# A change to a kernel

A Trainium2 kernel in Tile for eight cores. Each change is traced through the code before it is run; then its result is given, and at the end why.

## The inputs

From the reference program:

~~~python
D_MODEL = 1024
BATCH = 1
SEQ = 1024
DEPTH = 1
POOL_WIDTH = 512
POOL_WINDOWS = (2, 4, 8, 16)
N_POOL_GROUPS = len(POOL_WINDOWS)
POOL_GROUP = POOL_WIDTH // N_POOL_GROUPS
N_Q_HEADS = 8
N_KV_HEADS = 2
HEAD_DIM = 64
Q_GROUP = N_Q_HEADS // N_KV_HEADS
Q_WIDTH = N_Q_HEADS * HEAD_DIM
KV_WIDTH = N_KV_HEADS * HEAD_DIM
WINDOW = 128
BLOCK = 128
N_BRANCHES = 2
IN_WIDTH = POOL_WIDTH + Q_WIDTH + 2 * KV_WIDTH + N_BRANCHES * D_MODEL
D_FF = ((8 * D_MODEL + 3 * 256 - 1) // (3 * 256)) * 256
EPS = 1e-6
kernel_name = "hybrid_pool_swa_gated_encoder"
_drawn_inputs = setup_float32
def setup_float32(seed: int = 0) -> dict:
    key = jax.random.key(0)
    ks = jax.random.split(key, 16)
    f32 = jnp.float32
    def dense(k, shape, fan_in):
        return jax.random.normal(k, shape, f32) * (fan_in ** -0.5)
    def gain(k, shape):
        return 1.0 + 0.05 * jax.random.normal(k, shape, f32)
    return {
        "x": jax.random.normal(ks[0], (BATCH, SEQ, D_MODEL), f32),
        "norm_mix": gain(ks[1], (DEPTH, D_MODEL)),
        "w_in": dense(ks[2], (DEPTH, D_MODEL, IN_WIDTH), D_MODEL),
        "w_pool_group": dense(ks[3], (DEPTH, N_POOL_GROUPS, POOL_GROUP, POOL_GROUP), POOL_GROUP),
        "pool_scale": gain(ks[4], (DEPTH, POOL_WIDTH)),
        "sink": 0.5 * jax.random.normal(ks[5], (DEPTH, N_Q_HEADS), f32),
        "w_pool_branch": dense(ks[6], (DEPTH, POOL_WIDTH, D_MODEL), POOL_WIDTH),
        "w_attn_branch": dense(ks[7], (DEPTH, Q_WIDTH, D_MODEL), Q_WIDTH),
        "w_out": dense(ks[8], (DEPTH, D_MODEL, D_MODEL), D_MODEL),
        "norm_ffn": gain(ks[9], (DEPTH, D_MODEL)),
        "w_ffn_gate": dense(ks[10], (DEPTH, D_MODEL, D_FF), D_MODEL),
        "w_ffn_up": dense(ks[11], (DEPTH, D_MODEL, D_FF), D_MODEL),
        "w_ffn_down": dense(ks[12], (DEPTH, D_FF, D_MODEL), D_FF),
        "norm_final": gain(ks[13], (D_MODEL,)),
    }
def setup_float32(seed=0):
    import zlib
    import numpy as np
    out = dict(_drawn_inputs(seed))
    spreads = {}
    factors = {'sink': 8.0}
    for name, (base, spread) in spreads.items():
        noise = np.random.default_rng([zlib.crc32(name.encode()), seed]).standard_normal(out[name].shape)
        drawn = base * np.exp(spread * noise) if base else spread * noise
        out[name] = __import__('jax').numpy.asarray(drawn.astype(out[name].dtype))
    for name, factor in factors.items():
        out[name] = (out[name] * factor).astype(out[name].dtype)
    return out
def setup_inputs():
    return {k: jnp.asarray(v).astype(jnp.bfloat16) for k, v in setup_float32(0).items()}
~~~

## The kernel

This version passes the check below.

~~~python
import numpy as np
import ml_dtypes
import concourse.bass as bass
import concourse.tile as tile
from concourse import mybir
from concourse.libnrt import (
    PhysicalAddress,
    get_dma_mask_from_physical,
    logical_to_physical_core_id,
)
from concourse.kernels.custom_comms.operand import DstId, remote_transfer
from concourse.masks import make_identity
BF = mybir.dt.bfloat16
F32 = mybir.dt.float32
ACT = mybir.ActivationFunctionType
ALU = mybir.AluOpType
NODE = 128
EPS = 1e-6
NEG = -1.0e30
def input_shard_spec():
    h = "hbm"
    return {
        "w_pool_group": (None, h, None, None),
        "pool_scale": (None, h),
        "sink": (None, h),
        "w_pool_branch": (None, None, h),
        "w_attn_branch": (None, None, h),
        "w_out": (None, h, None),
        "w_ffn_gate": (None, None, h),
        "w_ffn_up": (None, None, h),
    }
def dist_table():
    out = np.zeros((8, 128, 2, 384), np.float32)
    a = np.arange(128)[:, None]
    c = np.arange(384)[None, :]
    ad = np.abs(a - c + 128)
    for r in range(8):
        for i in range(2):
            kpos = (r // 2 * 2 + i - 1) * 128 + c
            ok = (ad <= 128) & (kpos >= 0) & (kpos < 1024)
            out[r, :, i, :] = np.where(ok, -ad * 2.0 ** (-4 * (r % 2)), NEG)
    return out.astype(ml_dtypes.bfloat16)
def pool_tables():
    win = (2, 4, 8, 16)
    main = np.zeros((8, 128, 2, 2, 256), np.float32)
    halo = np.zeros((8, 32, 2, 256), np.float32)
    for r in range(8):
        pair, par = r // 2, r % 2
        for g in range(2):
            w = win[2 * par + g]
            for tl in range(256):
                t = 256 * pair + tl
                lo, hi = max(t - w // 2, 0), min(t + w // 2, 1024)
                for s in range(lo, hi):
                    sl = s - 256 * pair
                    v = 1.0 / (hi - lo) - (1.0 if s == t else 0.0)
                    if 0 <= sl < 256:
                        main[r, sl % 128, sl // 128, g, tl] = v
                    elif sl < 0:
                        halo[r, sl + 16, g, tl] = v
                    else:
                        halo[r, sl - 256 + 16, g, tl] = v
    return main.astype(ml_dtypes.bfloat16), halo.astype(ml_dtypes.bfloat16)
def order_table():
    out = np.zeros((2, 128, 128), np.float32)
    a = np.arange(128)
    for par in range(2):
        out[par, (a + 64 * par) % 128, a] = 1.0
    return out.astype(ml_dtypes.bfloat16)
def _phys(arm, rank):
    chip = arm.logical - arm.logical % 8
    return logical_to_physical_core_id(chip + rank, arm.node_id_4 & 1, trn_type="TRN2")
def kernel(tc, ins, outs):
    nc = tc.nc
    out = outs[0]
    x = ins["x"][0].rearrange("(b p) d -> b p d", p=128)
    w_in = ins["w_in"][0].rearrange("(ko p) n -> p ko n", p=128)
    from contextlib import ExitStack
    with ExitStack() as es:
        sb = es.enter_context(tc.sbuf_pool(name="sb", bufs=1))
        work = es.enter_context(tc.sbuf_pool(name="work", bufs=2))
        junk = es.enter_context(tc.sbuf_pool(name="junk", bufs=1))
        pp = es.enter_context(tc.tile_pool(name="pp", bufs=8, space=bass.MemoryType.PSUM))
        es.enter_context(tc.manual_schedule())
        mixes = ExitStack()
        scp = mixes.enter_context(tc.sbuf_pool(name="scp", bufs=8))
        mx = mixes.enter_context(tc.sbuf_pool(name="mx", bufs=1))
        def ps(shape, dt=F32):
            return pp.tile(shape, dt, tag="ps", name="ps")
        kv_r = sb.tile([128, 2, 192], BF, name="kv_r")
        zh = sb.tile([32, 256], BF, name="zh")
        pool_r = sb.tile([128, 2, 256], BF, name="pool_r")
        attn_r = [sb.tile([128, 2, 128], BF, name=f"attn_r{i}") for i in range(2)]
        o_r = [sb.tile([128, 512], BF, name=f"o_r{i}") for i in range(4)]
        act_r = sb.tile([128, 11, 64], BF, name="act_r")
        f_r = sb.tile([128, 512], BF, name="f_r")
        chunks = [(0, 0, 64, 2), (1, 0, 32, 4), (1, 32, 32, 4)]
        gatl = [nc.dram_tensor(f"gatl{c}", (8, R, 1024), BF, kind="Internal") for c, (_, _, R, _) in enumerate(chunks)]
        xs = [sb.tile([128, 1024], BF, name=f"xs{i}") for i in range(2)]
        grow = sb.tile([8, 128], BF, name="grow")
        grow2 = sb.tile([10, 128], BF, name="grow2")
        wq = mx.tile([128, 8, 256], BF, name="wq")
        wkv = mx.tile([128, 8, 128], BF, name="wkv")
        for arm in tc.SwitchCoreId([mybir.EngineType.SP], n=NODE):
            r = arm.logical % 8
            b0 = r // 2 * 2
            q0 = 512 + r % 2 * 256
            k0 = 1024 + r % 2 * 64
            nc.sync.dma_start(xs[0][:], x[b0])
            nc.sync.dma_start(grow[:], ins["norm_mix"][0].rearrange("(ko p) -> ko p", p=128))
            nc.sync.dma_start(xs[1][:], x[b0 + 1])
            for k in (slice(0, 4), slice(4, 8)):
                nc.sync.dma_start(wq[:, k, :], w_in[:, k, q0 : q0 + 256])
            nc.sync.dma_start(wkv[:, :, 0:64], w_in[:, :, k0 : k0 + 64])
            nc.sync.dma_start(wkv[:, :, 64:128], w_in[:, :, k0 + 128 : k0 + 192])
        nc.sync.dma_start(grow2[0:8, :], ins["norm_ffn"][0].rearrange("(ko p) -> ko p", p=128))
        nc.sync.dma_start(grow2[8:10, :], ins["pool_scale"][0].rearrange("(g p) -> g p", p=128))
        pid = nc.sync.partition_id()
        par = pid % 2
        H = (slice(0, 512), slice(512, 1024))
        queue = []
        loads = []
        def after(ins_, name):
            tc.add_manual_dep(
                ins_,
                name,
                mybir.DependencyInfo(mybir.DependencyClass.Sync, mybir.DependencyReason.DATA),
                reason="short load queue",
            )
        def load(dst, src, cap=4, counts=2):
            d = nc.sync.dma_start(dst, src)
            if cap and len(queue) >= 2 * cap:
                after(d.ins, queue[-2 * cap])
            queue.extend([d.ins.name] * counts)
            return d.ins
        def load_k(dst, src, n, step, cap=4):
            for k in range(0, n, step):
                e = min(n, k + step)
                loads.append(load(dst[:, k:e, :], src[:, k:e, :], cap))
        ms = sb.tile([128, 2, 2], F32, name="ms")
        gain1 = sb.tile([128, 8], F32, name="gain1")
        cols = sb.tile([128, 10], F32, name="cols")
        gain2, pscale = cols[:, 0:8], cols[:, 8:10]
        cc = es.enter_context(
            tc.collective(
                replica_groups=[list(range(8))],
                shared_outs=[t[:] for t in (kv_r, zh, pool_r, *attn_r, *o_r, act_r, f_r)] + [t[:, :, :] for t in gatl],
                sems=16 + 1,
            )
        )
        def swap(slot, dst, src, expected=2500):
            sem = cc.sems[slot]
            for arm in tc.SwitchCoreId([mybir.EngineType.Pool], n=NODE):
                pa = PhysicalAddress.from_phys(arm.pa.phys ^ 1)
                cc.remote_dma_fused(
                    [
                        remote_transfer(
                            dst_ids=[DstId(rid=pa.rid, pnc=pa.pnc)],
                            dma_engine_mask=0xFFFF,
                            remote_sem=sem.sem,
                            src=src,
                            dst=dst,
                        )
                    ],
                    local_sem=cc.sems[12],
                )
                if slot != 16:
                    cc.wait_inc(cc.sems[12], 16, acquire_for_writing=[src])
            cc.wait_inc(sem, 16, acquire=[dst], expected_ns=expected)
        def to_neighbors(slot, left, right, whole, expected=2500):
            for arm in tc.SwitchCoreId([mybir.EngineType.Pool], n=2 * NODE):
                r = arm.logical % 8
                ends = []
                for step, (src, dst) in ((6, left), (2, right)):
                    there = _phys(arm, (r + step) % 8)
                    ends.append((there, get_dma_mask_from_physical(_phys(arm, r), there), src, dst))
                few = min(range(2), key=lambda e: bin(ends[e][1]).count("1"))
                masks = [m & ~ends[few][1] if e != few else m for e, (_, m, _, _) in enumerate(ends)]
                assert all(bin(m).count("1") == 8 for m in masks)
                cc.remote_dma_fused(
                    [
                        remote_transfer(
                            dst_ids=[DstId(rid=pa.rid, pnc=pa.pnc)],
                            dma_engine_mask=m,
                            remote_sem=cc.sems[slot].sem,
                            src=src,
                            dst=dst,
                        )
                        for m, (there, _, src, dst) in zip(masks, ends)
                        for pa in [PhysicalAddress.from_phys(there)]
                    ],
                    local_sem=cc.sems[12],
                )
                cc.wait_inc(cc.sems[12], 16, acquire_for_writing=[left[0], right[0]])
            cc.wait_inc(cc.sems[slot], 16, acquire=[whole], expected_ns=expected)
        warm = sb.tile([128, 512], BF, tag="gfl0", name="warm")
        nc.vector.memset(warm[:], 0.0)
        ident = sb.tile([128, 128], BF, name="ident")
        make_identity(nc, ident[:])
        neg_half = sb.tile([128, 1], F32, name="neg_half")
        nc.vector.memset(neg_half[:], -0.5)
        eps = sb.tile([128, 2], F32, name="eps")
        nc.vector.memset(eps[:, 0:1], 0.0)
        nc.vector.memset(eps[:, 1:2], EPS)
        qsc = sb.tile([128, 2], F32, name="qsc")
        for a in range(2):
            for m in range(2):
                nc.vector.memset(qsc[a * 64 : a * 64 + 64, m : m + 1], 0.125 * 2.0 ** (2 * m + a + 1))
        nc.vector.memset(ms[:, :, 0:1], EPS)
        identf = sb.tile([128, 128], F32, name="identf")
        nc.vector.tensor_copy(identf[:], ident[:])
        onesf = sb.tile([128, 128], F32, name="onesf")
        nc.vector.memset(onesf[:], 1.0)
        pw_ = ps([128, 512])
        for _ in range(5):
            nc.tensor.matmul(pw_[:], warm[:, 0:128], warm[:], start=True, stop=True)
        d_tab = nc.inline_tensor(dist_table(), name="d_tab")
        mm_np, mh_np = pool_tables()
        mm_tab = nc.inline_tensor(mm_np, name="mm_tab")
        mh_tab = nc.inline_tensor(mh_np, name="mh_tab")
        sinkb = sb.tile([128, 4], BF, name="sinkb")
        load(sinkb[:], ins["sink"][0:1, :].to_broadcast([128, 4]), 0)
        wz = mx.tile([128, 8, 256], BF, name="wz")
        load_k(wz, w_in[:, :, bass.ds(par * 256, 256)], 8, 4, 0)
        d_sb = mx.tile([128, 2, 384], BF, name="d_sb")
        load(d_sb[:], d_tab[bass.ds(pid, 1)].rearrange("o p i k -> p (o i) k"), 0)
        mh_sb = mx.tile([32, 2, 256], BF, name="mh_sb")
        load(mh_sb[:], mh_tab[bass.ds(pid, 1)].rearrange("o p g t -> p (o g) t"), 0)
        wgrp = sb.tile([128, 2, 128], BF, name="wgrp")
        load(wgrp[:], ins["w_pool_group"][0].rearrange("g c d -> c g d"), 0)
        wg = [mx.tile([128, 8, 512], BF, name=f"wg{b}") for b in range(2)]
        load_k(wg[0], w_in[:, :, bass.ds(par * 512 + 1280, 512)], 8, 2, 0)
        held0 = loads[-4]
        mm_sb = mx.tile([128, 2, 2, 256], BF, name="mm_sb")
        load(mm_sb[:], mm_tab[bass.ds(pid, 1)].rearrange("o p s g t -> p (o s) g t"))
        load_k(wg[1], w_in[:, :, bass.ds(par * 512 + 2304, 512)], 8, 2)
        wbr = [sb.tile([128, 4, 512], BF, name=f"wbr{b}") for b in range(2)]
        for b, n in enumerate(("w_pool_branch", "w_attn_branch")):
            src = ins[n][0].rearrange("(h ko p) n -> h p ko n", p=128, ko=2)
            load(wbr[b][:, 0:2, :], src[bass.ds(par, 1)].rearrange("o p k n -> p (o k) n"))
            load(wbr[b][:, 2:4, :], src[bass.ds(1 - par, 1)].rearrange("o p k n -> p (o k) n"))
        wo = sb.tile([128, 4, 1024], BF, name="wo")
        wos = ins["w_out"][0].rearrange("(ko p) n -> p ko n", p=128)
        for k in range(4):
            for n in H:
                load(wo[:, k, n], wos[:, k, n], 4, 1)
        order = sb.tile([128, 128], BF, name="order")
        order_tab = nc.inline_tensor(order_table(), name="order_tab")
        load(order[:], order_tab[bass.ds(par, 1)].rearrange("o p n -> p (o n)"), 4, 0)
        wgate = sb.tile([128, 8, 1408], BF, name="wgate")
        wup = sb.tile([128, 8, 1408], BF, name="wup")
        sg = ins["w_ffn_gate"][0].rearrange("(ko p) n -> p ko n", p=128)
        su = ins["w_ffn_up"][0].rearrange("(ko p) n -> p ko n", p=128)
        fgrp = [(0, 4), (4, 8), (8, 11)]
        held = None
        for f0, f1 in fgrp:
            s = slice(f0 * 128, f1 * 128)
            load_k(wgate[:, :, s], sg[:, :, s], 8, 2)
            load_k(wup[:, :, s], su[:, :, s], 8, 2)
            held = held or (f0 and loads[-12])
        uT = [mx.tile([128, 8, 128], BF, name=f"uT{i}") for i in range(2)]
        rstd = sb.tile([128, 2], F32, name="rstd")
        def stat_dve(src, acc, n=512, eps=EPS):
            sq = junk.tile([128, 512], BF, tag="sq", name="sq")
            nc.vector.tensor_tensor_reduce(sq[:, 0:n], src, src, 1.0 / 1024, eps, ALU.mult, ALU.add, acc)
        def stat_act(src, acc, n=512):
            sq = junk.tile([128, 1024], BF, tag="sqa", name="sqa")
            nc.scalar.activation(sq[:, 0:n], src, ACT.Square, scale=1.0 / 32, accum_out=acc)
        def rsq(dst, a, b):
            nc.gpsimd.tensor_tensor(a, a, b, ALU.add)
            nc.gpsimd.tensor_tensor(dst, a, neg_half[:, 0:1], ALU.pow)
        def xT(xn):
            pts = [ps([128, 4, 128], BF), ps([128, 4, 128], BF)]
            for k in range(8):
                nc.tensor.transpose(pts[k // 4][:, k % 4, :], xn[:, k * 128 : (k + 1) * 128], ident[:])
            return pts
        def evac_dve(dst, pts, gain, n=0):
            nc.vector.tensor_tensor(
                dst[:, 4 * n : 4 * n + 4, :],
                pts[n][:],
                gain[:, 4 * n : 4 * n + 4].unsqueeze(2).to_broadcast([128, 4, 128]),
                ALU.mult,
            )
        def evac_act(dst, pts, gain):
            for k in range(4):
                nc.scalar.activation(dst[:, 4 + k, :], pts[1][:, k, :], ACT.Copy, scale=gain[:, 4 + k : 5 + k])
        def norm1_e(j, pt):
            evac_dve(uT[j], pt, gain1)
            evac_act(uT[j], pt, gain1)
        def stats1(j):
            sq = junk.tile([128, 1024], BF, tag="sqa", name="sqa")
            nc.scalar.activation(sq[:], xs[j][:], ACT.Square, scale=1.0 / 32, accum_out=ms[:, j, 1:2])
            rsq(rstd[:, j : j + 1], ms[:, j, 0:1], ms[:, j, 1:2])
        qT = mx.tile([128, 2, 256], BF, name="qT")
        qn = [mx.tile([128, 256], BF, name=f"qn{i}") for i in range(2)]
        kT = mx.tile([128, 512], BF, name="kT")
        kv = [sb.tile([128, 192], BF, name=f"kv{i}") for i in range(2)]
        kvs = [kv_r[:, 0, :], kv[0][:], kv[1][:], kv_r[:, 1, :]]
        def q_mm(i):
            pq = ps([128, 256])
            for k in range(8):
                nc.tensor.matmul(pq[:], uT[i][:, k, :], wq[:, k, :], start=k == 0, stop=k == 7)
            nc.scalar.activation(qn[i][:], pq[:], ACT.Copy, scale=rstd[:, i : i + 1])
        def q_T(i):
            pt = ps([128, 2, 128], BF)
            for m in range(2):
                nc.tensor.transpose(pt[:, m, :], qn[i][:, m * 128 : (m + 1) * 128], ident[:])
            nc.vector.tensor_tensor(
                qT[:, :, i * 128 : (i + 1) * 128],
                pt[:],
                qsc[:].unsqueeze(2).to_broadcast([128, 2, 128]),
                ALU.mult,
            )
        def kv_mm(i):
            pk = ps([128, 128])
            for k in range(8):
                nc.tensor.matmul(pk[:], uT[i][:, k, :], wkv[:, k, :], start=k == 0, stop=k == 7)
            r = rstd[:, i : i + 1]
            nc.scalar.activation(
                kv[i][:, 0:128].rearrange("p (a d) -> p a d", a=2),
                pk[:, 0:64].unsqueeze(1).to_broadcast([128, 2, 64]),
                ACT.Copy,
                scale=r,
            )
            return nc.vector.tensor_scalar(kv[i][:, 128:192], pk[:, 64:128], r, None, ALU.mult)
        def k_T(*js):
            pt = ps([128, len(js) * 128 + 10], BF)
            for n, j in enumerate(js):
                nc.tensor.transpose(pt[:, n * 128 : (n + 1) * 128], kvs[j][:, 0:128], ident[:])
            nc.vector.tensor_copy(kT[:, js[0] * 128 : (js[-1] + 1) * 128], pt[:, 0 : len(js) * 128])
            return pt
        diag = mx.tile([128, 2, 128], F32, tag="dT", name="diag")
        rb = mx.tile([128, 2, 128], F32, name="rb")
        un = [mx.tile([128, 8, 128], BF, name=f"un{i}") for i in range(2)]
        def spread():
            pr = ps([128, 2, 128])
            nc.tensor.matmul(
                pr[:].rearrange("p i t -> p (i t)"), onesf[:], diag[:].rearrange("p i t -> p (i t)"), start=True, stop=True
            )
            nc.vector.tensor_copy(rb[:], pr[:])
        def unorm(i):
            nc.gpsimd.tensor_tensor(
                un[i][:], uT[i][:], rb[:, i, :].unsqueeze(1).to_broadcast([128, 8, 128]), ALU.mult
            )
        pgr = ps([128, 8], BF)
        nc.tensor.transpose(pgr[:], grow[:], ident[0:8, 0:8])
        nc.vector.tensor_copy(gain1[:], pgr[:])
        stats1(0)
        stats1(1)
        for i in range(2):
            nc.gpsimd.tensor_scalar(diag[:, i, :], identf[:], rstd[:, i : i + 1], None, ALU.mult)
        nsink = sb.tile([128, 4], F32, name="nsink")
        nc.gpsimd.tensor_scalar(nsink[:], sinkb[:], -1.0, None, ALU.mult)
        t0 = xT(xs[0])
        evac_dve(uT[0], t0, gain1, 0)
        evac_dve(uT[0], t0, gain1, 1)
        t1 = xT(xs[1])
        norm1_e(1, t1)
        q_mm(0)
        q_mm(1)
        after(held0, kv_mm(0).ins.name)
        kv_mm(1)
        to_neighbors(14, (kv[0][:], kv_r[:, 1, :]), (kv[1][:], kv_r[:, 0, :]), kv_r[:])
        spread()
        q_T(0)
        q_T(1)
        k_T(1, 2)
        unorm(0)
        scs = {}
        nm = [sb.tile([128, 4], F32, name=f"nm{i}") for i in range(2)]
        def scores(i, hs_=range(4)):
            for h in hs_:
                a, hh = h % 2, h // 2
                pt = ps([128, 384])
                nc.tensor.matmul(
                    pt[:],
                    qT[a * 64 : a * 64 + 64, hh, i * 128 : (i + 1) * 128],
                    kT[a * 64 : a * 64 + 64, i * 128 : i * 128 + 384],
                    start=True,
                    stop=True,
                )
                sc = scp.tile([128, 384], F32, tag="sc", name="sc")
                scs[i, h] = sc
                nc.vector.tensor_tensor_reduce(
                    sc[:], pt[:], d_sb[:, i, :], -(2.0 ** -(h + 1)), nsink[:, h : h + 1], ALU.add, ALU.min, nm[i][:, h : h + 1]
                )
        probs = [mx.tile([128, 4, 384], BF, name=f"p{i}") for i in range(2)]
        sums = [sb.tile([128, 4], F32, name=f"sums{i}") for i in range(2)]
        es_ = [sb.tile([128, 4], F32, name=f"es{i}") for i in range(2)]
        rden = [sb.tile([128, 4], F32, name=f"rden{i}") for i in range(2)]
        def soft_a(i, hs_=range(4)):
            for h in hs_:
                nc.scalar.activation(
                    probs[i][:, h, :],
                    scs[i, h][:],
                    ACT.Exp,
                    bias=nm[i][:, h : h + 1],
                    scale=-1.0,
                    accum_out=sums[i][:, h : h + 1],
                )
            if 3 in hs_:
                nc.vector.tensor_tensor(es_[i][:], nm[i][:], nsink[:], ALU.subtract)
                nc.scalar.activation(es_[i][:], es_[i][:], ACT.Exp)
        def soft_b(i):
            nc.vector.tensor_tensor(sums[i][:], sums[i][:], es_[i][:], ALU.add)
            nc.vector.reciprocal(rden[i][:], sums[i][:])
            for h in range(4):
                nc.vector.tensor_scalar(probs[i][:, h, :], probs[i][:, h, :], rden[i][:, h : h + 1], None, ALU.mult)
        z = sb.tile([128, 2, 256], BF, name="z")
        def z_mm(b, mid=None):
            pz = ps([128, 256])
            for k in range(8):
                if mid and k == 4:
                    mid()
                nc.tensor.matmul(pz[:], uT[b][:, k, :], wz[:, k, :], start=k == 0, stop=k == 7)
            nc.scalar.activation(z[:, b, :], pz[:], ACT.Copy, scale=rstd[:, b : b + 1])
        z_mm(0)
        z_mm(1)
        k_T(0)
        pt = k_T(3)
        scores(0)
        nc.tensor.transpose(pt[:, 128:138], grow2[:], ident[0:10, 0:10])
        nc.vector.tensor_copy(cols[:], pt[:, 128:138])
        to_neighbors(15, (z[0:16, 0, :], zh[16:32, :]), (z[112:128, 1, :], zh[0:16, :]), zh[:])
        unorm(1)
        soft_a(0)
        scores(1, range(2))
        soft_a(1, range(2))
        th = {}
        def gates(b, i):
            gates_th(b, i, gates_mm(b, i))
        def gates_mm(b, i, ms=range(4), pg=None, ks=range(8)):
            pg = pg or ps([128, 4, 128])
            for k in ks:
                for m in ms:
                    nc.tensor.matmul(
                        pg[:, m, :],
                        wg[b][:, k, m * 128 : (m + 1) * 128],
                        un[i][:, k, :],
                        start=k == 0 and m == ms[0],
                        stop=k == 7 and m == ms[-1],
                    )
            return pg
        def gates_th(b, i, pg):
            t = mx.tile([128, 4, 128], BF, name=f"th{b}{i}")
            nc.scalar.activation(t[:], pg[:], ACT.Tanh, scale=0.5)
            th[b, i] = t
        attn_o = [sb.tile([128, 2, 128], BF, name=f"attn_o{i}") for i in range(2)]
        pTs = [mx.tile([128, 3, 2, 2, 128], BF, name=f"pT{i}") for i in range(2)]
        def p_T(i):
            for hh in range(2):
                pt = ps([128, 3, 2, 128], BF)
                for a in range(2):
                    for kb in range(3):
                        nc.tensor.transpose(
                            pt[:, kb, a, :], probs[i][:, hh * 2 + a, kb * 128 : (kb + 1) * 128], ident[:]
                        )
                nc.vector.tensor_copy(pTs[i][:, :, :, hh, :], pt[:])
        def p_V(i):
            po = ps([128, 2, 128])
            for kb in range(3):
                for a in range(2):
                    nc.tensor.matmul(
                        po[a * 64 : a * 64 + 64, :, :],
                        kvs[i + kb][:, 128:192],
                        pTs[i][:, kb, a, :, :],
                        start=kb == 0,
                        stop=kb == 2,
                    )
            return po
        def p_V_e(i, po):
            nc.vector.tensor_copy(attn_o[i][:], po[:])
            swap(1 + i, attn_r[i][:], attn_o[i][:])
        mg = {}
        def branch(b, i):
            pb = ps([128, 4, 128])
            if b == 0:
                rhs = [pool_o[:, k, i * 128 : (i + 1) * 128] for k in range(2)]
                rhs += [pool_r[:, k, i * 128 : (i + 1) * 128] for k in range(2)]
            else:
                rhs = [attn_o[i][:, k, :] for k in range(2)] + [attn_r[i][:, k, :] for k in range(2)]
            for m in range(4):
                for k in range(4):
                    nc.tensor.matmul(
                        pb[:, m, :],
                        wbr[b][:, k, m * 128 : (m + 1) * 128],
                        rhs[k],
                        start=k == 0,
                        stop=k == 3,
                    )
            mg[b, i] = pb
        mT = {}
        ms_ = {}
        def gated(b, i, ks=slice(0, 4)):
            if (b, i) not in ms_:
                ms_[b, i] = mx.tile([128, 4, 128], BF, name=f"mg{b}{i}")
            nc.vector.scalar_tensor_tensor(
                ms_[b, i][:, ks, :], th[b, i][:, ks, :], 1.0, mg[b, i][:, ks, :], ALU.add, ALU.mult
            )
        def merge(b, i):
            mT[i] = mx.tile([128, 4, 128], BF, name=f"mT{i}")
            for ks in (slice(0, 2), slice(2, 4)):
                gated(b, i, ks)
                nc.vector.tensor_tensor(mT[i][:, ks, :], ms_[0, i][:, ks, :], ms_[1, i][:, ks, :], ALU.add)
        hs = [sb.tile([128, 1024], F32, name=f"h{i}") for i in range(2)]
        ob = [sb.tile([128, 1024], BF, name=f"ob{i}") for i in range(2)]
        def w_out(i, ns=(0, 1)):
            for n in ns:
                pw = ps([128, 512])
                for k in range(4):
                    nc.tensor.matmul(pw[:], mT[i][:, k, :], wo[:, k, H[n]], start=k == 0, stop=k == 3)
                ev = nc.scalar.activation(ob[i][:, H[n]], pw[:], ACT.Copy, scale=0.5)
                nc.vector.scalar_tensor_tensor(
                    hs[i][:, H[n]], pw[:], 0.5, xs[i][:, H[n]], ALU.mult, ALU.add
                )
                if i == 0 and n == 1:
                    after(held, ev.ins.name)
                swap(3 + 2 * i + n, o_r[2 * i + n][:], ob[i][:, H[n]])
        ms2 = sb.tile([128, 2, 2], F32, name="ms2")
        rstd2 = sb.tile([128, 2], F32, name="rstd2")
        u2 = [sb.tile([128, 8, 128], BF, name=f"u2{i}") for i in range(2)]
        def sum_stats(hc, rcv, mst, dst, mid=None):
            nc.vector.tensor_tensor(hc[:, H[0]], hc[:, H[0]], rcv[0][:], ALU.add)
            stat_act(hc[:, H[0]], mst[:, 0:1])
            if mid:
                mid()
            nc.gpsimd.tensor_scalar(mst[:, 0:1], mst[:, 0:1], EPS, None, ALU.add)
            nc.vector.tensor_tensor(hc[:, H[1]], hc[:, H[1]], rcv[1][:], ALU.add)
            stat_dve(hc[:, H[1]], mst[:, 1:2], eps=mst[:, 0:1])
            nc.gpsimd.tensor_tensor(dst, mst[:, 1:2], neg_half[:, 0:1], ALU.pow)
        def norm2_a(i, mid=None):
            sum_stats(hs[i], o_r[2 * i : 2 * i + 2], ms2[:, i, :], rstd2[:, i : i + 1], mid)
        def norm2_x(i):
            xn = work.tile([128, 1024], BF, tag="xn", name="xn")
            r = rstd2[:, i : i + 1]
            nc.vector.tensor_scalar(xn[:, H[0]], hs[i][:, H[0]], r, None, ALU.mult)
            if i:
                nc.scalar.activation(xn[:, H[1]], hs[i][:, H[1]], ACT.Copy, scale=r)
            else:
                nc.vector.tensor_scalar(xn[:, H[1]], hs[i][:, H[1]], r, None, ALU.mult)
            return xn
        def norm2_b(i, xn):
            pt = [ps([128, 4, 128]), ps([128, 4, 128])]
            for k in range(8):
                nc.tensor.matmul(
                    pt[k // 4][:, k % 4, :], xn[:, k * 128 : (k + 1) * 128], order[:], start=True, stop=True
                )
            evac_dve(u2[i], pt, gain2)
            evac_act(u2[i], pt, gain2)
        pg00 = gates_mm(0, 0)
        dT = mx.tile([128, 2, 256], BF, tag="dT", name="dT")
        pd = ps([128, 2, 256])
        for g in range(2):
            gs = slice(g * 128, (g + 1) * 128)
            for b in range(2):
                nc.tensor.matmul(pd[:, g, :], z[:, b, gs], mm_sb[:, b, g, :], start=b == 0, stop=False)
            nc.tensor.matmul(pd[:, g, :], zh[:, gs], mh_sb[:, g, :], start=False, stop=True)
        pool_o = sb.tile([128, 2, 256], BF, name="pool_o")
        pg10 = gates_mm(1, 0, ks=range(4))
        soft_b(0)
        nc.vector.tensor_copy(dT[:], pd[:])
        gates_th(0, 0, pg00)
        p_T(0)
        py = ps([128, 2, 256])
        for g in range(2):
            nc.tensor.matmul(py[:, g, :], wgrp[:, g, :], dT[:, g, :], start=True, stop=True)
        for g in range(2):
            nc.scalar.activation(pool_o[:, g, :], py[:, g, :], ACT.Copy, scale=pscale[:, g : g + 1])
        swap(0, pool_r[:], pool_o[:])
        gates_th(1, 0, gates_mm(1, 0, pg=pg10, ks=range(4, 8)))
        scores(1, range(2, 3))
        p_V_e(0, p_V(0))
        scores(1, range(3, 4))
        soft_a(1, range(2, 4))
        pg01 = gates_mm(0, 1, ks=range(4))
        branch(0, 0)
        soft_b(1)
        gated(0, 0)
        branch(1, 0)
        merge(1, 0)
        p_T(1)
        gates_mm(0, 1, pg=pg01, ks=range(4, 6))
        w_out(0)
        branch(0, 1)
        po1 = p_V(1)
        gates_mm(0, 1, pg=pg01, ks=range(6, 8))
        norm2_a(0, lambda: p_V_e(1, po1))
        gates_th(0, 1, pg01)
        gated(0, 1)
        pg11 = gates_mm(1, 1)
        branch(1, 1)
        gates_th(1, 1, pg11)
        x2 = norm2_x(0)
        merge(1, 1)
        norm2_b(0, x2)
        w_out(1)
        mixes.close()
        fp = es.enter_context(tc.sbuf_pool(name="fp", bufs=1, reuse_waits="tile"))
        wdn = [fp.tile([128, 11, 1024], BF, name=f"wdn{h}") for h in range(2)]
        sd = ins["w_ffn_down"][0].rearrange("(h ko p) n -> h p ko n", h=2, p=128)
        def load_wdn(h):
            src = sd[bass.ds(1 - par if h else par, 1)].rearrange("o p k n -> p (o k) n")
            load_k(wdn[h], src, 11, 1, 4 - h)
        load_wdn(0)
        gfl = []
        pairm = []
        for c, (_, _, R, P) in enumerate(chunks[:2]):
            w = 1024 // P
            g = sb.tile([128, w], BF, tag=f"gfl{c}", name=f"gfl{c}")
            src = ins["norm_final"].rearrange("(n w) -> n w", n=P)
            load(g[:], src.unsqueeze(1).to_broadcast([P, R, w]), 0, 0)
            gfl.append(g)
            same = (np.arange(128)[:, None] % R == np.arange(128)[None, :] % R).astype(np.float32)
            p = sb.tile([128, 128], F32, name=f"pairm{c}")
            load(p[:], nc.inline_tensor(same, name=f"pair_tab{c}")[:, :], 0, 0)
            pairm.append(p)
        gfl.append(gfl[1])
        pairm.append(pairm[1])
        act = [fp.tile([128, 2, 11, 64], BF, name=f"act{i}") for i in range(2)]
        def gate_up(i, g):
            gate_up_e(i, g, *gate_up_mm(i, g))
        def gate_up_mm(i, g):
            f0, f1 = fgrp[g]
            nf = f1 - f0
            pgt = ps([128, 2, nf, 64])
            pup = ps([128, 2, nf, 64])
            for w, pt in ((wgate, pgt), (wup, pup)):
                for f in range(f0, f1):
                    for k in range(8):
                        nc.tensor.matmul(
                            pt[:, :, f - f0, :],
                            w[:, k, f * 128 : (f + 1) * 128],
                            u2[i][:, k, :].rearrange("p (h r) -> p h r", h=2),
                            start=k == 0,
                            stop=k == 7,
                        )
            return pgt, pup
        def gate_up_t(nf, pgt):
            t = work.tile([128, 2, nf, 64], BF, tag="t", name="t")
            nc.scalar.activation(t[:], pgt[:], ACT.Tanh, scale=0.5)
            return t
        def gate_up_e(i, g, pgt, pup, t=None):
            f0, f1 = fgrp[g]
            nf = f1 - f0
            if t is None:
                t = gate_up_t(nf, pgt)
            sg_ = work.tile([128, 2, nf, 64], BF, tag="sg", name="sg")
            nc.vector.scalar_tensor_tensor(sg_[:], t[:], 1.0, pgt[:], ALU.add, ALU.mult)
            nc.vector.scalar_tensor_tensor(
                act[i][:, :, f0:f1, :],
                sg_[:],
                0.5,
                pup[:],
                ALU.mult,
                ALU.mult,
            )
            if i and g == 1:
                swap(8, act_r[:, 0:f1, :], act[i][:, 1, 0:f1, :])
            elif i and g == 2:
                swap(16, act_r[:, f0:f1, :], act[i][:, 1, f0:f1, :])
        width = [1024 // P for *_, P in chunks]
        hl = [fp.tile([128, w], F32, name=f"hl{c}") for c, w in enumerate(width[:2])]
        hsb = fp.tile([128, 1024], BF, name="hsb")
        yl = [fp.tile([128, w], BF, name=f"yl{c}") for c, w in enumerate(width)]
        msl = [sb.tile([128, 1], F32, name=f"msl{c}") for c in range(3)]
        stdl = [sb.tile([128, 1], F32, name=f"stdl{c}") for c in range(3)]
        rstdl = [sb.tile([128, 1], F32, name=f"rstdl{c}") for c in range(3)]
        def residual():
            for arm in tc.SwitchCoreId([mybir.EngineType.Pool], n=NODE):
                mine = arm.logical % 2 * 64
                for c, (b, r0, R, P) in enumerate(chunks[:2]):
                    w = width[c]
                    r = mine + r0
                    for n in range(P):
                        nc.gpsimd.dma_start(hl[c][n * R : (n + 1) * R, :], hs[b][r : r + R, n * w : (n + 1) * w])
        def down(c, h, k0, k1, first=False, last=False):
            b, r0, R, P = chunks[c]
            w = width[c]
            a = act_r[:] if h else act[b][:, 0, :, :]
            if c == 2 and first:
                for n in range(P):
                    nc.tensor.matmul(
                        pd_[c][n * R : (n + 1) * R, 0:w],
                        order[:, r0 : r0 + R],
                        hsb[:, n * w : (n + 1) * w],
                        start=True,
                        stop=False,
                        tile_position=(0, n * R),
                    )
                first = False
            for k in range(k0, k1):
                for n in range(P):
                    nc.tensor.matmul(
                        pd_[c][n * R : (n + 1) * R, 0:w],
                        a[:, k, r0 : r0 + R],
                        wdn[h][:, k, n * w : (n + 1) * w],
                        start=first and k == k0,
                        stop=last and k == k1 - 1,
                        tile_position=(0, n * R),
                    )
        def down_other():
            pw = ps([128, 512])
            for k in range(11):
                for n in range(2):
                    nc.tensor.matmul(
                        pw[n * 64 : (n + 1) * 64, :],
                        act[0][:, 1, k, :],
                        wdn[0][:, k, H[n]],
                        start=k == 0,
                        stop=k == 10,
                        tile_position=(0, n * 64),
                    )
            fb = fp.tile([128, 512], BF, name="fb")
            nc.scalar.activation(fb[:], pw[:], ACT.Copy)
            swap(7, f_r[:], fb[:])
        def stats(c):
            w = width[c]
            if c == 2:
                stat_act(pd_[c][:, 0:w], msl[c][:], w)
                return
            if c == 0:
                nc.vector.tensor_tensor(hl[c][:], hl[c][:], f_r[:], ALU.add)
            nc.vector.tensor_tensor(hl[c][:], pd_[c][:, 0:w], hl[c][:], ALU.add)
            stat_dve(hl[c][:], msl[c][:], w, EPS / chunks[c][3])
        def row_stats(c):
            pr = ps([128, 1])
            if c == 0:
                nc.tensor.matmul(pr[:], pairm[c][:], msl[c][:], start=True, stop=True)
                nc.vector.tensor_copy(stdl[c][:], pr[:])
                nc.gpsimd.tensor_tensor(rstdl[c][:], stdl[c][:], neg_half[:, 0:1], ALU.pow)
                return
            for n in range(4):
                p = slice(n * 32, n * 32 + 32)
                nc.tensor.matmul(
                    pr[p, :], pairm[c][:, p], msl[c][:], start=True, stop=True, tile_position=(0, n * 32)
                )
            nc.scalar.activation(stdl[c][:], pr[:], ACT.Sqrt, bias=eps[:, c - 1 : c])
            nc.vector.reciprocal(rstdl[c][:], stdl[c][:])
        def final(c):
            if c == 0:
                nc.vector.scalar_tensor_tensor(yl[c][:], hl[c][:], rstdl[c][:], gfl[c][:], ALU.mult, ALU.mult)
            else:
                h = hl[c][:] if c == 1 else pd_[c][:, 0:256]
                nc.vector.scalar_tensor_tensor(yl[c][:], h, rstdl[c][:], gfl[c][:], ALU.mult, ALU.mult)
        def gmask(arm, r):
            return get_dma_mask_from_physical(_phys(arm, r), _phys(arm, 0))
        def send(c):
            _, _, R, P = chunks[c]
            w = width[c]
            for arm in tc.SwitchCoreId([mybir.EngineType.Pool], n=2 * NODE):
                r = arm.logical % 8
                if r == 0:
                    continue
                pa = PhysicalAddress.from_phys(_phys(arm, 0))
                bits = [1 << i for i in range(16) if gmask(arm, r) >> i & 1]
                cc.remote_dma_fused(
                    [
                        remote_transfer(
                            dst_ids=[DstId(rid=pa.rid, pnc=pa.pnc)],
                            dma_engine_mask=sum(bits[n::P]),
                            remote_sem=cc.sems[9 + c].sem,
                            src=yl[c][n * R : (n + 1) * R, :],
                            dst=gatl[c][r, :, n * w : (n + 1) * w],
                        )
                        for n in range(P)
                    ],
                    local_sem=cc.sems[13],
                )
                if c == 2:
                    srcs = [t[:] for t in yl]
                    cc.wait_inc(cc.sems[13], 3 * len(bits), acquire_for_writing=srcs, block_collective=True)
        p0 = gate_up_mm(0, 0)
        norm2_a(1)
        gate_up_e(0, 0, *p0)
        x2 = norm2_x(1)
        gate_up(0, 1)
        norm2_b(1, x2)
        residual()
        nc.scalar.activation(hsb[:], hs[1][:], ACT.Copy)
        load_wdn(1)
        gate_up(0, 2)
        gate_up(1, 0)
        pd_ = [ps([128, 512])]
        down_other()
        down(0, 0, 0, 11, first=True, last=True)
        stats(0)
        p11 = gate_up_mm(1, 1)
        gate_up_e(1, 1, *p11)
        row_stats(0)
        final(0)
        send(0)
        p12 = gate_up_mm(1, 2)
        t12 = gate_up_t(3, p12[0])
        nc.scalar.activation(stdl[1][:], neg_half[:], ACT.Sqrt, scale=-1.0)
        pd_ += [ps([128, 512]), ps([128, 512])]
        down(1, 0, 0, 8, first=True)
        gate_up_e(1, 2, *p12, t12)
        down(1, 1, 0, 8)
        down(2, 0, 0, 8, first=True)
        down(1, 0, 8, 11)
        down(1, 1, 8, 11, last=True)
        stats(1)
        down(2, 0, 8, 11)
        down(2, 1, 0, 6)
        row_stats(1)
        final(1)
        send(1)
        down(2, 1, 6, 11, last=True)
        stats(2)
        row_stats(2)
        final(2)
        send(2)
        cc.wait_inc(cc.sems[12], 16, acquire_for_writing=[act[1][:]], block_collective=True)
        rows = out[0].rearrange("(p b h r) d -> b p h r d", b=2, h=2, r=64)
        engines = [mybir.EngineType.Pool, mybir.EngineType.SP, mybir.EngineType.Activation]
        for arm in tc.SwitchCoreId(engines, n=2 * NODE):
            if arm.logical % 8 != 0:
                continue
            cnt = sum(bin(gmask(arm, r)).count("1") for r in range(1, 8))
            dst = [rows[b][:, :, r0 : r0 + R, :] for b, r0, R, _ in chunks]
            def own(eng, c):
                eng.dma_start(dst[c][0, 0].rearrange("r (n k) -> n r k", n=chunks[c][3]), yl[c][:])
            own(nc.sync, 0)
            own(nc.scalar, 1)
            own(nc.scalar, 2)
            for c in range(3):
                cc.wait_inc(cc.sems[9 + c], cnt, acquire=[gatl[c][:, :, :]], expected_ns=1500)
                nc.sync.dma_start(dst[c][1:4], gatl[c][2:8].rearrange("(p h) r d -> p h r d", h=2))
                (nc.scalar if c else nc.sync).dma_start(dst[c][0, 1], gatl[c][1])
~~~

## The check

Each version is built for the chip and then run in the instruction-level simulator with its race detector on. The run must end, and the outputs must be finite and agree with the reference within bounds. A version can fail by a data race, a semaphore race, a deadlock, NaN or inf, wrong values, a read of memory that it has not written, or a refusal by the build. The simulator fills memory that was never written with NaN and refuses most reads of bytes that still belong to an earlier tile. Tile gives a tile its slot at its first write; tiles of one tag take their slots in the order in which the code first writes them, while other ready work may be reordered; a deadlock over slots is found when the kernel is built. The race detector takes semaphore waits and drains, with what follows from them, as order. Queue order serves between TensorE's matmuls and transposes, except in the row-tile case below; on another engine it does not order a compute instruction's write after an earlier compute instruction's read, whatever the distance. It also counts as data races, when nothing orders them, two engines on one PSUM bank and 32-partition quadrant, reads included; two matmuls from different row tiles of one tiling mode into one bank and quadrant; and two Pool instructions in which different Q7 cores both read or both write the same 16 partitions, the cores being counted from each operand's start partition. A wait on an engine's compute instruction covers its earlier compute instructions. Most reads of SBUF or PSUM bytes last written under another tensor's name are refused, padding included.

## Change 1, to the kernel above

~~~diff
--- before.py
+++ after.py
@@ -42,8 +42,8 @@
     return out.astype(ml_dtypes.bfloat16)
 def pool_tables():
     win = (2, 4, 8, 16)
-    main = np.zeros((8, 128, 2, 2, 256), np.float32)
-    halo = np.zeros((8, 32, 2, 256), np.float32)
+    main = np.zeros((8, 128, 2, 2, 136), np.float32)
+    halo = np.zeros((8, 128, 2, 2, 8), np.float32)
     for r in range(8):
         pair, par = r // 2, r % 2
         for g in range(2):
@@ -55,11 +55,11 @@
                     sl = s - 256 * pair
                     v = 1.0 / (hi - lo) - (1.0 if s == t else 0.0)
                     if 0 <= sl < 256:
-                        main[r, sl % 128, sl // 128, g, tl] = v
+                        main[r, sl % 128, sl // 128, g, tl - sl // 128 * 120] = v
                     elif sl < 0:
-                        halo[r, sl + 16, g, tl] = v
+                        halo[r, sl + 16, g, 0, tl] = v
                     else:
-                        halo[r, sl - 256 + 16, g, tl] = v
+                        halo[r, sl - 256 + 16, g, 1, tl - 248] = v
     return main.astype(ml_dtypes.bfloat16), halo.astype(ml_dtypes.bfloat16)
 def order_table():
     out = np.zeros((2, 128, 128), np.float32)
@@ -88,7 +88,7 @@
         def ps(shape, dt=F32):
             return pp.tile(shape, dt, tag="ps", name="ps")
         kv_r = sb.tile([128, 2, 192], BF, name="kv_r")
-        zh = sb.tile([32, 256], BF, name="zh")
+        zh = sb.tile([128, 256], BF, name="zh")
         pool_r = sb.tile([128, 2, 256], BF, name="pool_r")
         attn_r = [sb.tile([128, 2, 128], BF, name=f"attn_r{i}") for i in range(2)]
         o_r = [sb.tile([128, 512], BF, name=f"o_r{i}") for i in range(4)]
@@ -144,7 +144,7 @@
         cc = es.enter_context(
             tc.collective(
                 replica_groups=[list(range(8))],
-                shared_outs=[t[:] for t in (kv_r, zh, pool_r, *attn_r, *o_r, act_r, f_r)] + [t[:, :, :] for t in gatl],
+                shared_outs=[t[:] for t in (kv_r, pool_r, *attn_r, *o_r, act_r, f_r)] + [zh[0:32, :]] + [t[:, :, :] for t in gatl],
                 sems=16 + 1,
             )
         )
@@ -193,6 +193,8 @@
                 )
                 cc.wait_inc(cc.sems[12], 16, acquire_for_writing=[left[0], right[0]])
             cc.wait_inc(cc.sems[slot], 16, acquire=[whole], expected_ns=expected)
+        nc.vector.memset(zh[32:64, :], 0.0)
+        nc.vector.memset(zh[64:128, :], 0.0)
         warm = sb.tile([128, 512], BF, tag="gfl0", name="warm")
         nc.vector.memset(warm[:], 0.0)
         ident = sb.tile([128, 128], BF, name="ident")
@@ -224,14 +226,14 @@
         load_k(wz, w_in[:, :, bass.ds(par * 256, 256)], 8, 4, 0)
         d_sb = mx.tile([128, 2, 384], BF, name="d_sb")
         load(d_sb[:], d_tab[bass.ds(pid, 1)].rearrange("o p i k -> p (o i) k"), 0)
-        mh_sb = mx.tile([32, 2, 256], BF, name="mh_sb")
-        load(mh_sb[:], mh_tab[bass.ds(pid, 1)].rearrange("o p g t -> p (o g) t"), 0)
+        mh_sb = mx.tile([128, 2, 2, 8], BF, name="mh_sb")
+        load(mh_sb[:], mh_tab[bass.ds(pid, 1)].rearrange("o p g e t -> p (o g) e t"), 0)
         wgrp = sb.tile([128, 2, 128], BF, name="wgrp")
         load(wgrp[:], ins["w_pool_group"][0].rearrange("g c d -> c g d"), 0)
         wg = [mx.tile([128, 8, 512], BF, name=f"wg{b}") for b in range(2)]
         load_k(wg[0], w_in[:, :, bass.ds(par * 512 + 1280, 512)], 8, 2, 0)
         held0 = loads[-4]
-        mm_sb = mx.tile([128, 2, 2, 256], BF, name="mm_sb")
+        mm_sb = mx.tile([128, 2, 2, 136], BF, name="mm_sb")
         load(mm_sb[:], mm_tab[bass.ds(pid, 1)].rearrange("o p s g t -> p (o s) g t"))
         load_k(wg[1], w_in[:, :, bass.ds(par * 512 + 2304, 512)], 8, 2)
         wbr = [sb.tile([128, 4, 512], BF, name=f"wbr{b}") for b in range(2)]
@@ -421,7 +423,7 @@
         scores(0)
         nc.tensor.transpose(pt[:, 128:138], grow2[:], ident[0:10, 0:10])
         nc.vector.tensor_copy(cols[:], pt[:, 128:138])
-        to_neighbors(15, (z[0:16, 0, :], zh[16:32, :]), (z[112:128, 1, :], zh[0:16, :]), zh[:])
+        to_neighbors(15, (z[0:16, 0, :], zh[16:32, :]), (z[112:128, 1, :], zh[0:16, :]), zh[0:32, :])
         unorm(1)
         soft_a(0)
         scores(1, range(2))
@@ -552,9 +554,12 @@
         pd = ps([128, 2, 256])
         for g in range(2):
             gs = slice(g * 128, (g + 1) * 128)
-            for b in range(2):
-                nc.tensor.matmul(pd[:, g, :], z[:, b, gs], mm_sb[:, b, g, :], start=b == 0, stop=False)
-            nc.tensor.matmul(pd[:, g, :], zh[:, gs], mh_sb[:, g, :], start=False, stop=True)
+            for b, t0, t1 in ((0, 0, 136), (1, 136, 256), (1, 120, 136)):
+                m = mm_sb[:, b, g, t0 - 120 * b : t1 - 120 * b]
+                nc.tensor.matmul(pd[:, g, t0:t1], z[:, b, gs], m, start=t0 == 0, stop=False)
+            for e in range(2):
+                t = slice(248 * e, 248 * e + 8)
+                nc.tensor.matmul(pd[:, g, t], zh[:, gs], mh_sb[:, g, e, :], start=False, stop=e == 1)
         pool_o = sb.tile([128, 2, 256], BF, name="pool_o")
         pg10 = gates_mm(1, 0, ks=range(4))
         soft_b(0)
~~~

### Trace

1. The diff, hunk by hunk.
 - `pool_tables`: `main` becomes (8,128,2,2,136) and `halo` (8,128,2,2,8), with new column offsets.
 - `zh` grows from 32 to 128 partitions, still 512 B per partition.
 - `shared_outs` names `zh[0:32, :]`, now after `f_r`.
 - Two DVE memsets write `zh[32:64, :]` and `zh[64:128, :]`.
 - `mh_sb` becomes [128,2,2,8] and `mm_sb` [128,2,2,136], with their loads.
 - `to_neighbors(15, ...)` acquires `zh[0:32, :]`.
 - The pooling loop into `pd` issues five matmuls per `g` in place of three.

2. Table `main`. Line: `main[r, sl % 128, sl // 128, g, tl - sl // 128 * 120] = v`. With the widest window, w=16, row s is used for t from s-7 to s+8. Block 0 (sl 0..127) gives tl 0..135, so the index is 0..135. Block 1 (sl 128..255) gives tl 121..255, so the index is 1..135. Can an index be negative and wrap silently? The least in block 1 is 121-120=1, so no. The last axis has 136 entries, and the largest index fits.

3. Table `halo`. For sl<0, s runs from t-8 to -1: rows 8..15, and tl is at most -1+8=7, index 0..7 with e=0. For sl≥256, t is at least 249, so `tl - 248` is 1..7; s is at most 255+7=262, row 22, e=1. Both fit in 8 columns. Rows 32..127 stay zero. The clamp to 0 and 1024 only shortens the ranges. Each edge's rows are zero in the other edge's plane, so nothing is counted twice.

4. Loads. `mh_tab[bass.ds(pid, 1)].rearrange("o p g e t -> p (o g) e t")` turns [1,128,2,2,8] into [128,2,2,8], the shape of `mh_sb`. The `mm_tab` load gives [128,2,2,136], matching `mm_sb`. Both remain single `load` calls with the same cap arguments, so `queue` keeps its entries; `loads` is appended only in `load_k`, so `held0 = loads[-4]` names the same instruction. All 128 partitions of `mh_sb` are written, and the DMA's partitions are dim 0 on the SBUF side.

5. Space. `mh_sb` goes from 2·256·2=1024 B to 2·2·8·2=64 B per partition; `mm_sb` from 2048 to 1088. `zh` stays 512 B, since fewer partitions still reserve bytes on all 128. `mx` shrinks, so its later tiles shift down. Does that shift make a tile of `fp` wait on something later? `fp` opens after `mixes.close()`, and every use of an `mx` tile, the last being `w_out(1)` reading `mT[1]`, is written before that. The waits that `reuse_waits="tile"` adds therefore point at earlier instructions, and no cycle comes from the shift.

6. Who writes `zh` before its first read? The reader is now `zh[:, gs]` over 128 partitions. Rows 0..15 and 16..31 come from the neighbours, through the unchanged destinations `zh[0:16, :]` and `zh[16:32, :]`. Rows 32..63 and 64..127 come from the two memsets, under the same tile. They start at 32 over 32 partitions and at 64 over 64, together covering 32..127. All 256 columns are covered, so no NaN filler can meet a zero of `mh_sb`. The reader is ordered after DVE by the dependency on the memsets, and after the arrivals by the acquire of `zh[0:32, :]`.

7. Can the memsets race with a neighbour's remote write that arrives early? The remote writes name partitions 0..31 and the memsets 32..127, so the bytes are disjoint. The memsets are DVE work with no input and wait for no later Pool step. Even a coarser dependency could only place them after the collective's opening and before the acquire; that order has no cycle. The shared list holds an AP for each entry, and `zh[0:32, :]` is again an AP covering both remote destinations. Moving its position in the list happens alike on all eight cores. Whether the builder demands a whole tile there is not visible in the printed lines.

8. Slot 15's counts. `to_neighbors` still sends two transfers with masks asserted at 8 engines each, and each core receives 8 from each side, 16 in all, matching `cc.wait_inc(cc.sems[slot], 16, ...)`. Only the expression for the acquired region changes, from `zh[:]` to `zh[0:32, :]`, and the region equals the one that arrives.

9. The pooling loop for g=0, `gs`=0:128.
 - (0,0,136): `m` is `mm_sb[:,0,0,0:136]`, `start=True`, output columns 0..135.
 - (1,136,256): `m` is 16:136, 120 columns, output 136..255, `start=False`.
 - (1,120,136): `m` is 0:16, output 120..135, `start=False`.
 - e=0: output 0..7; e=1: output 248..255.
 Each slice length equals its output length. Block 1 contributes to tl 121..255 in full, and block 0 to 0..135 in full.

10. Written-bits. Does the second matmul, without `start`, add onto an older tile's data in columns 136..255? `pd` is [128,2,256] fp32, 2048 B, one bank. The Trainium skill's PSUM page states that a `first_mm` matmul clears the bits of the whole 2 KiB bank on the quadrants it writes. M is 128 here, so all four quadrants are cleared. The second matmul finds bits clear in 136..255 and overwrites. The third finds bits set by the first in 120..135 and adds. The two halo matmuls find set bits at both ends and add.

11. For g=1, `start=True` on bank columns 256..391 clears the bits of g=0's columns too. Does that lose g=0? All five of its matmuls have been issued, and the clear touches bits and not data, so the sums survive. Columns 392..511 then find clear bits and are overwritten, 376..391 add, and the halo adds at 256..263 and 504..511. No later matmul without `start` returns to g=0. The same overwrite-on-clear form appears in `gates_mm`, where `start=k == 0 and m == ms[0]` leaves m=1..3 to find clear bits; the rule of step 10 covers both.

12. Bank hazards. All ten matmuls use K=128, so no different row tiles meet in the bank; the former K=32 form is gone. The only other reader is `nc.vector.tensor_copy(dT[:], pd[:])`, after them with a data dependency. The matmuls are in TensorE order, and their writes land in issue order. Operands are bf16 in SBUF with fp32 PSUM output, N at most 136, so each is legal.

13. Names. The loop rebinds `t0`, `t1`, `t`, `m`, `b` and `e` in the scope of `kernel`. Does a closure read one later? `t0` and `t1` were the transposes' results, consumed by `evac_dve` and `norm1_e` before. `gates_th` and `gate_up_e` hold their own `t`; `gates_mm`, `branch` and `q_T` their own `m`; `load_k` its own `e`; the comprehensions theirs. `pt` and `es` are not touched. No closure sees a rebound name.

14. Weighing. Tables, slices and accumulation reproduce the full-width product, dropping only zero terms. The riskiest new access is the 128-partition read of `zh[:, gs]`, closed by the two memsets together with the acquire of `zh[0:32, :]`; next is the start-less write to columns 136..255, closed by the whole-bank clear. The remaining doubt is the builder's treatment of a partial tile in `shared_outs` with local writes beside it. The forecast is a pass.

Verdict before the run: it passes the check (chance of passing: 88 in 100).

### Result

The version passed the check.

## Why change 1 passed

A near version failed with a data race:

~~~text
concourse.bass_interp.WorkerRaceCondition: Worker process crashed during simulation: 1 (exit code 1), 2 (exit code 1), 5 (exit code 1), 6 (exit code 1)
Worker 1 raised bass_rust.RaceCondition: Multi-core race on zh_115: prior op issued by core 0, current op issued by core 2 (detected on core 0)
WRITE(zh_115) without proper synchronization with prior op WRITE(zh_115) which is core 0 DVE instruction #1, but this WRITE is only synchronized with core 0 DVE instructions through #0.
Prior Instruction I-1038 : DVE Memset wait:S[DMAHOSTGEN0_88]>=16 out=[dt.uint32@zh_115_set:[[128, 128], [1, 128]]] mode=Const constant=0  layer=timed_kernel
[cut]
~~~

From that version to this one:

~~~diff
--- before.py
+++ after.py
@@ -145,5 +145,5 @@
             tc.collective(
                 replica_groups=[list(range(8))],
-                shared_outs=[t[:] for t in (kv_r, zh, pool_r, *attn_r, *o_r, act_r, f_r)] + [t[:, :, :] for t in gatl],
+                shared_outs=[t[:] for t in (kv_r, pool_r, *attn_r, *o_r, act_r, f_r)] + [zh[0:32, :]] + [t[:, :, :] for t in gatl],
                 sems=16 + 1,
             )
@@ -194,5 +194,6 @@
                 cc.wait_inc(cc.sems[12], 16, acquire_for_writing=[left[0], right[0]])
             cc.wait_inc(cc.sems[slot], 16, acquire=[whole], expected_ns=expected)
-        nc.vector.memset(zh[:], 0.0)
+        nc.vector.memset(zh[32:64, :], 0.0)
+        nc.vector.memset(zh[64:128, :], 0.0)
         warm = sb.tile([128, 512], BF, tag="gfl0", name="warm")
         nc.vector.memset(warm[:], 0.0)
@@ -554,7 +555,7 @@
         for g in range(2):
             gs = slice(g * 128, (g + 1) * 128)
-            for b in range(2):
-                t = slice(120 * b, 120 * b + 136)
-                nc.tensor.matmul(pd[:, g, t], z[:, b, gs], mm_sb[:, b, g, :], start=b == 0, stop=False)
+            for b, t0, t1 in ((0, 0, 136), (1, 136, 256), (1, 120, 136)):
+                m = mm_sb[:, b, g, t0 - 120 * b : t1 - 120 * b]
+                nc.tensor.matmul(pd[:, g, t0:t1], z[:, b, gs], m, start=t0 == 0, stop=False)
             for e in range(2):
                 t = slice(248 * e, 248 * e + 8)
~~~

The easiest place to break was the zero fill of the new rows of `zh`. Peer cores write `zh[16:32, :]` and `zh[0:16, :]` remotely, and the only wait on the receiver, `cc.wait_inc(cc.sems[slot], 16, acquire=[whole], ...)`, orders this core's later accesses after the arrival. It does not order a peer's write after this core's earlier memset.

The near version had `nc.vector.memset(zh[:], 0.0)`, which also writes rows 0 to 31. Its message names a DVE Memset of `zh_115` over 128 partitions, I-1038 on core 0, as the prior write, and a write issued by core 2, synchronized with core 0's DVE only through #0 while the memset is #1. The message is cut before naming the remote op, but the only remote writes of `zh` in the code are the slot 15 halo transfers, and core 2's left neighbour is core 0.

Here `memset(zh[32:64, :])` and `memset(zh[64:128, :])` touch only rows that no peer writes, so there is no shared byte to order. They still cover rows 32 to 127 before the 128-partition read `zh[:, gs]`.

The near version also named the whole of `zh` in `shared_outs`, and its matmul pair differed: its second slice, 120 to 255 with `start=False`, mixed added and fresh columns. The message shown names neither. In this version columns 136 to 255 are overwritten on clear bits and 120 to 135 added, as the PSUM page states.

On a chip. No chip run of this version is shown, and a pass in the simulator leaves that open.

The trace in hindsight. The forecast was right. Step 7 decided it: remote writes name partitions 0 to 31 and the memsets 32 to 127. One aside there is true of cycles but is no safeguard against a race: "Even a coarser dependency could only place them after the collective's opening and before the acquire; that order has no cycle." The near version shows that an overlapping memset in that same position races with the peer's write, so disjointness alone protects it, not position. The recounted table indices, slice lengths (136, 120, 16, 8, 8) and bytes in steps 2 to 5 and 9 hold. The result settles the doubt left open in steps 7 and 14: the builder takes the partial `zh[0:32, :]` in `shared_outs`.

To carry over. When a buffer that peers write remotely gains a local fill, check that the fill's rows are disjoint from every remote destination, or that something orders the peers' writes after it; the receiver's own `wait_inc` does not.
